# A change to a kernel

A Trainium2 kernel in raw Bass. Each change is traced through the code before it is run; then its result is given, and at the end why.

## The inputs

From the reference program:

~~~python
D_MODEL = 1024
BATCH = 1
SEQ = 256
DEPTH = 2
HEAD_DIM = 64
ATT_HEADS = D_MODEL // HEAD_DIM
ATT_WIDTH = ATT_HEADS * HEAD_DIM
ROT_DIM = HEAD_DIM // 4
ROPE_THETA = 500000.0
DILATED_PATTERNS = ((128, 1), (512, 4), (2048, 16))
MAX_REACH = 2048
Q_BLOCK = 128
SSM_WIDTH = D_MODEL // 2
SSM_GROUP = 16
SSM_GROUPS = SSM_WIDTH // SSM_GROUP
SSM_STATE = 64
POOL_WIDTH = 2 * D_MODEL
POOL_WINDOWS = (2, 4, 8, 16)
POOL_GROUP = POOL_WIDTH // len(POOL_WINDOWS)
EVEN_IN = 4 * ATT_WIDTH + 2 * SSM_WIDTH
EVEN_OUT = ATT_WIDTH + SSM_WIDTH
ODD_IN = 2 * POOL_WIDTH
N_EVEN = (DEPTH + 1) // 2
N_ODD = DEPTH // 2
RMS_EPS = 1e-6
RET_HEAD_DIM = 128
RET_WIDTH = D_MODEL // 2
RET_HEADS = RET_WIDTH // RET_HEAD_DIM
HGRN_HEAD_DIM = 128
HGRN_WIDTH = D_MODEL - RET_WIDTH
HGRN_HEADS = HGRN_WIDTH // HGRN_HEAD_DIM
MIX_WIDTH = RET_WIDTH + HGRN_WIDTH
IN_WIDTHS = [RET_WIDTH] * 4 + [HGRN_WIDTH] * 5
IN_COLS = sum(IN_WIDTHS)
RET_CHUNK = 128
HGRN_CHUNK = 64
ROPE_BASE = 10000.0
def setup_inputs(seed=0):
    out = dict(first_inputs(seed))
    for name, value in second_inputs(seed + 1).items():
        if name != "x":
            out[name + "_2"] = value
    return out
def setup_inputs(seed=0):
    import zlib
    import numpy as np
    out = dict(_drawn_inputs(seed))
    spreads = {}
    factors = {'ssm_a_re': 8.0,
     'ssm_glu_b': 5.917,
     'norm1_g_2': 2.822,
     'ret_norm_g_2': 6.363,
     'hgrn_norm_g_2': 6.573,
     'lower_bounds_2': 8.0,
     'norm2_g_2': 4.292,
     'final_norm_g_2': 2.832}
    for name, (base, spread) in spreads.items():
        noise = np.random.default_rng([zlib.crc32(name.encode()), seed]).standard_normal(out[name].shape)
        drawn = base * np.exp(spread * noise) if base else spread * noise
        out[name] = __import__('jax').numpy.asarray(drawn.astype(out[name].dtype))
    for name, factor in factors.items():
        out[name] = (out[name] * factor).astype(out[name].dtype)
    return out
~~~

## The kernel

This version passes the check below. Parts that the changes do not touch are left out, as marked.

~~~python
from contextlib import ExitStack
import math
from itertools import product
import numpy as np
import concourse.bass as bass
from concourse import mybir
F32 = mybir.dt.float32
F32R = mybir.dt.float32r
U8 = mybir.dt.uint8
ALU = mybir.AluOpType
ACT = mybir.ActivationFunctionType
X = mybir.AxisListType.X
P = 128
S = 256
D = 1024
NT = S // P
# ... lines 17 to 25 left out
RH, RD = 4, 128
LEVELS = 8
NE, CAP, FF = 16, 32, 1024
# ... lines 29 to 33 left out
ONCE, HALVED = WHEEL, WHEEL + 1
# ... lines 35 to 66 left out
    mult = (d <= 128).astype(float) + ((d % 4 == 0) & (d <= 512)) + ((d % 16 == 0) & (d <= 2048))
# ... lines 68 to 107 left out
        self.eng, self.sem, self.n = eng, sem, 0
# ... lines 109 to 116 left out
def build(nc, a, out):
    with ExitStack() as ctx:
        def sb(name, shape, dt=F32):
            return ctx.enter_context(nc.sbuf_tensor(name, shape, dt))
        def sem(name):
            return ctx.enter_context(nc.semaphore(name))
# ... lines 123 to 125 left out
        with ExitStack() as names:
            ring, xs, board = [names.enter_context(nc.sbuf_tensor(n, shape, F32)) for n, shape in shared]
# ... lines 128 to 132 left out
        row = row_half[:, 0:D]
# ... lines 134 to 136 left out
        ssq = sb("ssq", [P, NT])
        std = sb("std", [P, NT])
        rstd = sb("rstd", [P, NT])
        DP = [ctx.enter_context(nc.psum_tensor(f"dense{i}", [P, 2, 512], F32)) for i in range(2)]
        WB = [ctx.enter_context(nc.psum_tensor(f"bank{i}", [P, 512], F32)) for i in range(4)]
# ... lines 142 to 178 left out
        rtmp = sb("rtmp", [P, 512])
# ... lines 180 to 183 left out
        eps = sb("eps", [P, 1])
# ... lines 185 to 236 left out
        at = [0]
# ... lines 238 to 250 left out
        wselT = next_area("p (i s) -> p i s", i=NT, s=P)
        sgate = next_area("p (n) -> p n", n=256)
        hid = next_area("p (m b) -> p m b", m=P, b=2)
        hidT = next_area("p (b c) -> p b c", b=2, c=P)
        ye = next_area("p (n) -> p n", n=256)
# ... lines 256 to 263 left out
        stat = sb("stat", [P, 8, 8])
# ... lines 265 to 284 left out
        FIRST2, OUT2, MOE = [], [], []
# ... lines 286 to 296 left out
        unit_done = sem("unit_done")
# ... lines 298 to 331 left out
        def slot_mem(s):
            return ring[:, s, :] if s < RING else board[:, EXTRA_AT + (s - RING) * SLOT:EXTRA_AT + (s - RING + 1) * SLOT]
# ... lines 334 to 353 left out
        row_in = sem("row_in")
        act_own, dve_own, pool_own = sem("act_own"), sem("dve_own"), sem("pool_own")
        x_ready = sem("x_ready")
        x_half = sem("x_half")
        std_ready = sem("std_ready")
# ... lines 359 to 442 left out
        ge_ps = sem("ge_ps")
        ge_sb = sem("ge_sb")
        xe_ps = sem("xe_ps")
        xe_sb = sem("xe_sb")
        gt_sb = sem("gt_sb")
        sg_sb = sem("sg_sb")
        hid_sb = sem("hid_sb")
# ... lines 450 to 460 stand in the diff
        mix_sb = sem("mix_sb")
        LV = 3 + 2 * (LEVELS - 1)
        PICKED = range(1, LEVELS - 2)
        PLAIN = [0, LEVELS - 2, LEVELS - 1, LEVELS]
        LP = 2 * len(PLAIN)
        block = ctx.enter_context(nc.Block())
        @block.sync
        def _(sp):
            sp.dma_start(vec[:], a["vectors"]).then_inc(vec_in, 16)
            for i in range(NT):
                sp.dma_start(x[:, i, :], a["x"][0][i * P:(i + 1) * P, :]).then_inc(x_in[i], 16)
            sp.dma_start(con[:, 0:P], a["constants"][:, 0:P]).then_inc(small_in, 16)
            src, _, _ = units[0]
            for k, landed_half in ((0, first_half), (4, landed[slot_no[0]])):
                sp.dma_start(slot_of(0)[:, k:k + 4], src[:, k:k + 4]).then_inc(landed_half, 16)
            def load(u):
                src, k, n = units[u]
                if free_at(place[u]):
                    sp.wait_ge(unit_done, free_at(place[u]))
                sp.dma_start(slot_of(u), src).then_inc(landed[slot_no[u]], 16)
            load(1)
            sp.dma_start(con[:, P:NCON], a["constants"][:, P:NCON]).then_inc(rest_in, 16)
            for u in range(2, FIRST2[0]):
                load(u)
            for l in range(2):
# ... lines 486 to 488 left out
                down = a["w_down_2"][l].rearrange("e (z p r) n -> e p z r n", z=2, r=4)
                def load_moe(e, j, turn=None):
                    u = MOE[l] + j
                    s = slot_no[u]
                    if turn is not None:
                        sp.wait_ge(unit_done, turn * (6 * TURN_E) + (u - WHEEL + 1))
                    elif j > HALVED:
                        sp.wait_ge(unit_done, u - (WHEEL if j - HALVED > WHEEL else WHEEL + 2) + 1)
                    elif s >= RING:
                        if s == RING:
                            sp.wait_ge(gm_sb, 4 * (l + 1))
                        sp.wait_ge(*((unit_done, OUT2[l] + 1), (rp_ps, RH * (l + 1)), (ho_ps, l + 1), (lg_ps, l + 1))[s - RING])
                    else:
                        sp.wait_ge(unit_done, free_at(place[u]))
                    j = j % 6
                    if j < 4:
                        src = halves[j % 2][bass.ds(e, 1), :, 4 * (j // 2):4 * (j // 2) + 4, :]
# ... lines 506 to 513 stand in the diff
                        src = down[bass.ds(e, 1), :, j - 4, :, :].rearrange("o p r n -> (o p) r n")
                        dst = slot_mem(s).rearrange("p (r n) -> p r n", r=4)
                    sp.dma_start(dst, src).then_inc(landed[s], 16)
                def load_half(n, last_use):
                    sp.wait_ge(*last_use)
                    src = down[HALVED // 6, :, 0, 2 * n:2 * n + 2, :].rearrange("p b n -> p (b n)")
                    sp.dma_start(half_mem[n], src).then_inc(half_in[n], 16)
                load_moe(0, 2)
                for u in range(OUT2[l], MOE[l]):
# ... lines 523 to 525 left out
                for j in range(6 * (HEAD_E + TURN_E)):
                    if j not in (2, 3, HALVED):
                        load_moe(j // 6, j)
                    if j == ONCE:
                        load_half(1, (lg_exp, 2 * (l + 1)))
                with sp.Fori(1, TURNS) as turn:
                    for j in range(6 * HEAD_E, 6 * (HEAD_E + TURN_E)):
# ... lines 533 to 542 stand in the diff
        def _(gp):
            own = Chain(gp, pool_own)
            g = nc.gpsimd
            g.memset(rtmp[:, 0:P], 0.0).then_inc(still_set, 1)
            gp.wait_ge(x_in[0], 16)
            gp.dma_start(b_rows, a["ssm_b"].rearrange("p (c f n) -> p c f n", c=4, f=2)).then_inc(bmat_in, 16)
            lo, hi = VEC["ssm_d"]
            for i in range(SL):
                gp.dma_start(skip[32 * i:32 * i + 32, :].rearrange("p (j c) -> p j c", j=4),
                             a["vectors"][:, lo:hi].rearrange("(j m) c -> m j c", j=4)).then_inc(skip_in, 16)
            gp.wait_ge(xt_ps, 4)
            gp.wait_ge(landed[slot_no[1]], 16)
            gp.dma_start(cmat, a["ssm_c"].rearrange("p (f t m) -> p f t m", f=2, t=SSM_TILES)).then_inc(cmat_in, 16)
            gp.wait_ge(rest_in, 16)
            for w, t in enumerate((q_tok, k_tok)):
                gp.wait_ge(dense_out, 3 + 2 * w)
                hv = t.rearrange("p i (h c) -> p i h c", c=HD)
                for i in range(NT):
# ... lines 561 to 563 left out
                    t4 = [rtmp[:, n * P:(n + 1) * P].rearrange("p (h c) -> p h c", c=8) for n in range(4)]
# ... lines 565 to 569 left out
                    g.tensor_tensor(x2, t4[2], t4[3], ALU.add).then_inc(rope_done, 1)
                    gp.wait_ge(rope_done, 4 * w + 2 * i + 2)
            for n in range(HEADS // 2):
                gp.wait_ge(summed, n + 1)
# ... lines 574 to 577 left out
                if n == 3:
                    gp.wait_ge(ssm_done, 1)
                    gp.dma_start(row[:], a["post_norm"][0:1, :].partition_broadcast(P)).then_inc(row_in, 16)
                    own.link(g.tensor_copy(gs_hi, gsT))
                    g.tensor_tensor(gs_lo, gsT, gs_hi.bitcast(F32), ALU.subtract).then_inc(gs_lo_done, 1)
            gp.wait_ge(pv_done, HEADS // 2)
            gp.dma_start(poolm, a["pool_mat"]).then_inc(pool_in, 16)
            gp.wait_ge(x_ready, 2)
            gp.dma_start(row[:], a["post_norm"][1:2, :].partition_broadcast(P)).then_inc(row_in, 16)
            gp.wait_ge(x_ready, 4)
            n_rot = 0
            for l in range(2):
                for w, t in enumerate((rq_tok, rk_tok)):
                    gp.wait_ge(dense_out, 26 + 11 * l + (1, 8)[w])
                    hv = t.rearrange("p i (h c) -> p i h c", c=RD)
                    for i in range(NT):
# ... lines 594 to 596 left out
                        t4 = [row[:, n * 256:(n + 1) * 256].rearrange("p (h c) -> p h c", c=64) for n in range(4)]
# ... lines 598 to 602 left out
                        g.tensor_tensor(x2, t4[2], t4[3], ALU.add).then_inc(rot_done, 1)
                        n_rot += 2
                        gp.wait_ge(rot_done, n_rot)
                gp.wait_ge(sel_ready, l + 1)
                with gp.Fori(0, NE) as e:
                    gp.wait_ge(csel_sb, e + (NE * l + 1))
                    gp.wait_ge(gt_ps, e + ((NE + 1) * l + 1))
                    for i in range(NT):
                        g.tensor_tensor(wsel[:, i], csel[:, i:i + 1, :].to_broadcast([P, 4, CAP]),
                                        aff[:, i, bass.ds(e, 1)].unsqueeze(2).to_broadcast([P, 4, CAP]),
                                        ALU.mult).then_inc(wsel_sb, 1)
# ... lines 614 to 619 stand in the diff
            s = nc.scalar
            def load_sqrt():
                own.link(s.activation(warm[:], eps[:], ACT.Sqrt))
            def rms(i, src):
                own.link(s.activation(xs[:, i, :], src, ACT.Square, accum_out=ssq[:, i:i + 1]))
                s.activation(std[:, i:i + 1], ssq[:, i:i + 1], ACT.Sqrt, scale=1.0 / D, bias=eps[:]).then_inc(std_ready, 1)
            def norm_between(last, k):
                load_sqrt()
                at = 2 * (k - 1)
                dense_rms = lambda i: rms_halves(i, DP[i], (half_ps, at + i + 1), (tile0_ps, k) if i == 0 else (unit_done, last + 1))
                sum_rms = lambda i: rms_halves(i, x[:, i, :].rearrange("p (b n) -> p b n", b=2), (sum_half, at + i + 1),
                                               (x_ready, at + i + 1))
# ... lines 632 to 639 left out
            def rms_halves(i, of, first, second):
                act.wait_ge(*first)
                own.link(s.activation(xs[:, i, 0:512], of[:, 0, :], ACT.Square, accum_out=stat[:, 7, 0:1]))
                own.go(s.activation(stat[:, 7, 1:2], stat[:, 7, 0:1], ACT.Identity, scale=1.0 / D, bias=eps[:]))
                act.wait_ge(*second)
                own.link(s.activation(xs[:, i, 512:1024], of[:, 1, :], ACT.Square, accum_out=ssq[:, i:i + 1]))
                s.activation(std[:, i:i + 1], ssq[:, i:i + 1], ACT.Sqrt, scale=1.0 / D, bias=stat[:, 7, 1:2]).then_inc(std_ready, 1)
            def gain_high(i, at):
                for half in range(2):
                    c = slice(4 * half, 4 * half + 4)
                    act.wait_ge(gained, 2 * (at + i) + half + 1)
                    s.activation(xT_r[:, c, i * P:(i + 1) * P], xs[:].rearrange("p i (c s) -> p c i s", c=DC)[:, c, i, :],
                                 ACT.Copy).then_inc(gain_hi, 1)
            def tok_out(u, dst, lo, scale=1.0, d=None):
                act.wait_ge(unit_done, u + 1)
                s.activation(dst[:, :, lo:lo + 512], DP[u % 2 if d is None else d][:], ACT.Copy, scale=scale).then_inc(dense_out, 1)
            def t_out(u, dst, c0, func=ACT.Copy, d=None):
                act.wait_ge(unit_done, u + 1)
# ... lines 658 to 673 left out
            s.activation(small[:, 8:10, :], small[:, 8:10, :], ACT.Sin, scale=TURN).then_inc(tiny, 1)
            act.wait_ge(xT_ready, 4)
            s.activation(x0_hi, xT[:], ACT.Copy).then_inc(x_hi_done, 1)
            for k in range(2):
                act.wait_ge(bmat_ps, 1)
                s.activation(bmat[:, 8 * k:8 * k + 8].rearrange("p t f m -> p (t f m)"), WB[k][:], ACT.Copy).then_inc(bmat_sb, 1)
            def sincos(c):
                act.wait_ge(frac_ready, 2)
                angle = cs[:, :, 4 * SB * c:4 * SB * (c + 1)]
                s.activation(angle, angle, ACT.Sin, scale=TURN).then_inc(cs_ready, 1)
            def blocks_in(j):
                act.wait_ge(u_ps, 1)
                s.activation(u_blocks.rearrange("p (c j) b -> p j c b", j=4)[:, j],
                             WB[j][:, 0:S].rearrange("p (c b) -> p c b", c=4), ACT.Copy).then_inc(u_sb, 1)
            def bpow_transposed(k):
                act.wait_ge(bt_ps, k + 1)
                both = bass.AP(tensor=cs.tensor, offset=B_AT + 2 * k * P, ap=[[BOARD, P], [2048, 2], [P, 2], [1, P]])
                s.activation(both, WB[2 + k % 2][:].rearrange("p (f t n) -> p f t n", f=2, t=2), ACT.Copy).then_inc(bt_sb, 1)
# ... lines 692 to 695 left out
            def tokens_out(i):
                act.wait_ge(yt_ps, 1)
                s.activation(yg.rearrange("p c (b i) -> p i c b", i=SL)[:, i],
                             WB[i][:, 0:S].rearrange("p (c b) -> p c b", c=4), ACT.Copy).then_inc(yg_ready, 1)
            def exps(n):
                for h in (2 * n, 2 * n + 1):
                    act.wait_ge(sc_max, 2 * h + 2)
                    e = esc[n % 2][:, h % 2]
                    s.activation(e[:, 0:1, :], e[:, 0:1, :], ACT.Exp, scale=-1.0, bias=nmax[:, h, 0:1],
                                 accum_out=esum[:, h, 0:1]).then_inc(sc_exp, 1)
                    s.activation(e[:, 1:3, :], e[:, 1:3, :], ACT.Exp, scale=-1.0, bias=nmax[:, h, 1:2],
                                 accum_out=esum[:, h, 1:2]).then_inc(sc_exp, 1)
            def high_part(u):
                act.wait_ge(landed[slot_no[u]], 16 * count_in[u])
                if high_place[u] > place[u] and free_at(high_place[u]):
                    act.wait_ge(unit_done, free_at(high_place[u]))
                s.activation(slot_of(u, True)[0], slot_of(u), ACT.Copy).then_inc(hi_done, 1)
            def high_half(u, half):
                if half == 0:
                    act.wait_ge(landed[slot_no[u]], 16 * count_in[u])
                    act.wait_ge(unit_done, free_at(high_place[u]))
                k = slice(4 * half, 4 * half + 4)
                s.activation(slot_of(u, True)[0][:, k], slot_of(u)[:, k], ACT.Copy).then_inc((hi_half, hi_done)[half], 1)
# ... lines 719 to 722 left out
            act.wait_ge(unit_done, 1)
            s.activation(u_steps, DP[0][:].rearrange("p z (c b i) -> p (z c) i b", c=2, i=SL), ACT.Copy).then_inc(dense_out, 1)
# ... lines 725 to 750 left out
            for b in range(8):
                act.wait_ge(qk_ps, b + 1)
                dst = (qT if b < 4 else kT)[:, 2 * (b % 4):2 * (b % 4) + 2, :]
                s.activation(dst, WB[b % 4][:].rearrange("p (c s) -> p c s", c=2), ACT.Copy).then_inc(qk_sb, 1)
                if b == 4:
                    s.activation(yg_hi, yg, ACT.Copy).then_inc(yg_hi_done, 1)
# ... lines 757 to 762 left out
            act.wait_ge(unit_done, 9)
            for c in range(4):
                s.activation(sg[:, c, :], DP[0][:, c // 2, (c % 2) * S:(c % 2 + 1) * S], ACT.Sigmoid,
                             bias=vc("glu_b", c)).then_inc(dense_out, 1)
# ... lines 767 to 779 left out
            def pool_high(g):
                act.wait_ge(mixed, g + 1)
                s.activation(mix_hi[:, 4 * g:4 * g + 4, :], u_rows[g % 2][:, :, PAD:PAD + S], ACT.Copy).then_inc(mix_sb, 1)
# ... lines 783 to 785 left out
            for b in range(2):
                act.wait_ge(mix_ps, b + 1)
                s.activation(mix_hi[:, 12 + 2 * b:14 + 2 * b, :], WB[b][:].rearrange("p (c s) -> p c s", c=2),
                             ACT.Copy).then_inc(mix_sb, 1)
# ... lines 790 to 806 left out
            for g, more in enumerate(((24, 25), (26,), (27,), ())):
# ... lines 808 to 810 left out
                s.activation(g_hi[:, 4 * g:4 * g + 4, :], gT[:, 4 * g:4 * g + 4, :], ACT.Copy).then_inc(g_hi_done, 1)
# ... lines 812 to 828 left out
            s.activation(lbt[:, 2, :], lbt[:, 0, :], ACT.Sigmoid, scale=-1.0).then_inc(lb_sig, 1)
            for l in range(2):
                u = FIRST2[l]
                if l:
                    high_part(u + 1)
                    for i in range(NT):
                        for half in range(2):
                            c = slice(4 * half, 4 * half + 4)
                            act.wait_ge(full_ready, 2 * i + half + 1)
                            s.activation(xT_r[:, c, i * P:(i + 1) * P], xs[:].rearrange("p i (c s) -> p c i s", c=DC)[:, c, i, :],
                                         ACT.Copy).then_inc(full_hi, 1)
# ... lines 840 to 843 left out
                for d in range(2):
                    high_part(u + 4 + d)
                    act.wait_ge(unit_done, u + d + 3)
                    z = DP[d][:].rearrange("p b (c s) -> p (b c) s", c=2)
                    s.activation(decays[:, 1 - d], z, ACT.Sigmoid).then_inc(dense_out, 1)
                    s.activation(k2[:, d], z, ACT.Sigmoid, scale=-1.0).then_inc(dense_out, 1)
                def mixed_keys(n):
# ... lines 851 to 855 left out
                    s.activation(kmix[n % 2].rearrange("p (m r n) -> p m r n", r=2, n=half),
                                 bass.AP(tensor=q2.tensor, offset=K2_AT, ap=dims), ACT.Copy).then_inc(km_ready, 1)
                def plain(n):
# ... lines 859 to 861 left out
                    for tl in range(NT):
                        src = WB[2 * (n % 2) + tl][:].rearrange("p (h t) -> p h t", h=RH)
                        if n in (0, LEVELS):
                            s.activation((cross if n else pairs)[:, tl], src, ACT.Copy).then_inc(lv_plain, 1)
                            continue
                        half = 1 << (n - 1)
                        for at in range(0, P, half):
                            rows, other = slice(at, at + half), slice(at ^ half, (at ^ half) + half)
# ... lines 870 to 888 left out
                for j in range(NT):
                    own.link(s.activation(rtmp[:], WB[2 + j][:], ACT.Square, scale=RD ** -0.5,
                                          accum_out=stat[:, 0, j:j + 1]))
                s.activation(stat[:, 1, 0:2], stat[:, 0, 0:2], ACT.Sqrt, scale=1.0 / 512, bias=eps[:]).then_inc(head_std, 1)
                tok_out(u + 6, rv_tok, 0, d=0)
                for w, t in enumerate((rqT, rkT)):
                    act.wait_ge(rt_ps, 2 * l + w + 1)
                    for b in range(2):
                        s.activation(t[:, 2 * b:2 * b + 2, :], WB[b][:].rearrange("p (c s) -> p c s", c=2),
                                     ACT.Copy).then_inc(rt_sb, 1)
# ... lines 899 to 903 left out
                for j in range(NT):
                    for h in range(RH):
                        own.link(s.activation(rtmp[:, 0:P], WB[2 + j][:, h * P:(h + 1) * P], ACT.Square,
                                              accum_out=stat[:, 2, 4 * j + h:4 * j + h + 1]))
                t_out(u + 8, rgT, 0, ACT.Silu, d=0)
                s.activation(stat[:, 3, :], stat[:, 2, :], ACT.Sqrt, scale=1.0 / RD, bias=eps[:]).then_inc(head_std, 1)
                load_sqrt()
                for i in range(NT):
                    act.wait_ge(x_ready, 5 + 6 * l + i)
                    rms(i, x[:, i, :])
                own.link(s.activation(warm[:], eps[:], ACT.Exp))
                act.wait_ge(lg_max, l + 1)
                for i in range(NT):
                    s.activation(affe[:, i, :], WB[0][:, NE * i:NE * i + NE], ACT.Exp, scale=rstd[:, i:i + 1],
                                 bias=stat[:, 5, i:i + 1], accum_out=stat[:, 6, i:i + 1]).then_inc(lg_exp, 1)
                with act.Fori(0, NE) as e:
                    act.wait_ge(unit_done, e * 6 + (MOE[l] + 4))
                    s.activation(sgate, WB[0][:, 0:256], ACT.Silu).then_inc(sg_sb, 1)
                    act.wait_ge(gt_ps, e + ((NE + 1) * l + 2))
                    s.activation(wselT, WB[1][:, 256:512].rearrange("p (i s) -> p i s", i=NT), ACT.Copy).then_inc(gt_sb, 1)
# ... lines 924 to 932 stand in the diff
            v = nc.vector
            tt, ts, stt = v.tensor_tensor, v.tensor_scalar, v.scalar_tensor_tensor
            v.memset(eps[:], EPS).then_inc(eps_set, 1)
            count = {"std": 0, "xt": 0, "hi": 0}
            def inverse(i):
# ... lines 938 to 945 stand in the diff
            def gain_out(i, name):
                for half in range(2):
                    count["xt"] += 1
                    dve.wait_ge(xt_ps, count["xt"])
                    g = vc(name)[:, 4 * half:4 * half + 4].unsqueeze(2).to_broadcast([P, 4, P])
                    tt(xT[:, 4 * half:4 * half + 4, i * P:(i + 1) * P],
                       WB[2 * i + half][:].rearrange("p (c s) -> p c s", c=4), g, ALU.mult).then_inc(xT_ready, 1)
            def gain_rows(i, name):
                for half in range(2):
                    count["xt"] += 1
                    dve.wait_ge(xt_ps, count["xt"])
                    c = slice(4 * half, 4 * half + 4)
                    tt(xs[:].rearrange("p i (c s) -> p c i s", c=DC)[:, c, i, :],
                       WB[2 * i + half][:].rearrange("p (c s) -> p c s", c=4),
                       vc(name)[:, c].unsqueeze(2).to_broadcast([P, 4, P]), ALU.mult).then_inc(gained, 1)
            def gain_low(i, low):
                for half in range(2):
                    count["hi"] += 1
                    dve.wait_ge(gain_hi, count["hi"])
                    c = slice(4 * half, 4 * half + 4)
                    tt(low[:, c, i, :], xs[:].rearrange("p i (c s) -> p c i s", c=DC)[:, c, i, :],
                       xT_r[:, c, i * P:(i + 1) * P].bitcast(F32), ALU.subtract).then_inc(xT_ready, 1)
            def add_rows(i, k):
                inverse(i)
                for b in range(2):
                    half = slice(512 * b, 512 * b + 512)
                    ins = stt(xs[:, i, half], DP[i][:, b, :], rstd[:, i:i + 1], row[:, half], ALU.mult, ALU.mult)
# ... lines 973 to 977 left out
                    tt(x[:, i, half], x[:, i, half], xs[:, i, half], ALU.add).then_inc((sum_half, x_ready)[b], 1)
            def norm_between(name):
                dve.wait_ge(row_in, 16)
                add_rows(0, 1)
                dve.wait_ge(x_ready, 1)
# ... lines 983 to 987 left out
                dve.wait_ge(x_ready, 2)
# ... lines 989 to 1033 left out
            def states(c):
# ... lines 1035 to 1056 left out
                tt(st[:, 1, :], by_cos[:, 1, :], by_sin[:, 0, :], ALU.add).then_inc(state_ready, 1)
# ... lines 1058 to 1081 left out
            v.memset(stat[:, 7, 0:1], 0.0).then_inc(bpow_ready, 1)
# ... lines 1083 to 1106 left out
            v.memset(stat[:, 7, 0:1], 0.0).then_inc(cpow_ready, 1)
            def whole_block(t):
# ... lines 1109 to 1111 left out
                stt(within[t], ident, skip[:, 4 * (t % 4) + t // 4:4 * (t % 4) + t // 4 + 1], WB[2 + t // 4 % 2][:, P * (t % 4):P * (t % 4) + P], ALU.mult,
                    ALU.add).then_inc(within_sb, 1)
# ... lines 1114 to 1157 left out
            def largest(n):
                dve.wait_ge(sc_ps, n + 1)
                e = esc[n % 2]
                for h in range(2):
                    v.tensor_tensor_reduce(e[:, h, 0, :], WB[h][:, 0:P], am[:, 0:P], -1.0, -MASKED,
                                           ALU.add, ALU.min, nmax[:, 2 * n + h, 0:1]).then_inc(sc_max, 1)
# ... lines 1164 to 1166 left out
            def invert(n):
                dve.wait_ge(sc_exp, 4 * n + 4)
                v.reciprocal(erec[:, 2 * n:2 * n + 2, :], esum[:, 2 * n:2 * n + 2, :]).then_inc(summed, 1)
# ... lines 1170 to 1206 left out
            def pool(g):
# ... lines 1208 to 1210 left out
                src = u_g
                for k in range(g + 1):
                    dst = sums[k % 2]
                    own.link(tt(dst[:, :, here], src[:, :, here], src[:, :, PAD - (1 << k):PAD + S - (1 << k)], ALU.add))
                    src = dst
                first = src[:, :, PAD:PAD + 8]
                own.link(tt(first, first, cn("pool_fix")[:, 8 * g:8 * g + 8].unsqueeze(1).to_broadcast([P, 4, 8]), ALU.mult))
                stt(u_g[:, :, here], src[:, :, here], 1.0 / w, u_g[:, :, here], ALU.mult, ALU.subtract).then_inc(mixed, 1)
# ... lines 1219 to 1247 left out
            for g, more in enumerate(((24, 25), (), (26,), ())):
                for u in more:
                    low_part(u)
                dve.wait_ge(unit_done, 23 + g)
# ... lines 1252 to 1260 left out
            dve.wait_ge(row_in, 32)
            for i in range(NT):
# ... lines 1263 to 1265 left out
                dve.wait_ge(x_ready, 3 + i)
# ... lines 1267 to 1278 left out
            for l in range(2):
# ... lines 1280 to 1283 left out
                for d in range(2):
# ... lines 1285 to 1292 left out
                    if d == 1:
                        tt(kdiag, k2[:, 0], k2[:, 1], ALU.add).then_inc(lv_ready, 1)
# ... lines 1295 to 1297 left out
                def pick(n):
                    dve.wait_ge(lv_ps, 9 * l + n + 1)
                    for tl in range(NT):
                        src = WB[2 * (n % 2) + tl][:].rearrange("p (h t) -> p h t", h=RH)
                        m = masks[:, n:n + 1, :].to_broadcast([P, RH, P])
                        v.copy_predicated(pairs[:, tl], m, src).then_inc(lv_sb, 1)
# ... lines 1304 to 1368 left out
                for j in range(NT):
                    tt(mix[:, j, 0:512].rearrange("p (h n) -> p h n", h=RH), WB[2 + j][:].rearrange("p (h n) -> p h n", h=RH),
                       stat[:, 3, 4 * j:4 * j + 4].unsqueeze(2).to_broadcast([P, RH, P]), ALU.mult).then_inc(mix_tok, 1)
# ... lines 1372 to 1374 left out
                def add_half(i, b):
                    half = slice(512 * b, 512 * b + 512)
                    tt(x[:, i, half], x[:, i, half], DP[i][:, b, :], ALU.add).then_inc((x_half, x_ready)[b], 1)
# ... lines 1378 to 1385 left out
                dve.wait_ge(unit_done, MOE[l])
# ... lines 1387 to 1391 left out
                stt(stat[:, 5, 0:2], stat[:, 4, 0:2], -1.0, rstd[:], ALU.mult, ALU.mult).then_inc(lg_max, 1)
                dve.wait_ge(lg_exp, 2 * (l + 1))
                own.link(v.reciprocal(stat[:, 6, 2:4], stat[:, 6, 0:2]))
                tt(aff, affe, stat[:, 6, 2:4].unsqueeze(2).to_broadcast([P, NT, NE]), ALU.mult).then_inc(aff_sb, 1)
# ... lines 1396 to 1408 left out
                tt(cselr, csel, rstd[:].unsqueeze(2).to_broadcast([P, NT, CAP]), ALU.mult).then_inc(csel_sb, 1)
# ... lines 1410 to 1421 left out
                def expert_out(e):
                    dve.wait_ge(unit_done, e * 6 + (MOE[l] + 6))
                    v.tensor_copy(ye, WB[3][:, 0:256]).then_inc(ye_sb, 1)
                def choose(e):
                    dve.wait_ge(wsel_sb, e * 2 + 2 * NE * l)
                    for i in range(NT):
                        stt(cselr[:, i, :], cn("slots"), slot[:, i, bass.ds(e, 1)], rstd[:, i:i + 1].to_broadcast([P, CAP]),
# ... lines 1429 to 1435 left out
                with dve.Fori(0, NE - 2) as e:
                    hidden(e)
                    chosen_rows(e + 1)
                    expert_out(e)
                    expert_input(e + 1)
                    choose(e + 2)
                hidden(NE - 2)
                chosen_rows(NE - 1)
# ... lines 1444 to 1461 stand in the diff
                            c = slice(4 * half, 4 * half + 4)
                            tt(rows_of(c, i), WB[2 * i + half][:].rearrange("p (c s) -> p c s", c=4),
                               vc("n1_1")[:, c].unsqueeze(2).to_broadcast([P, 4, P]), ALU.mult).then_inc(full_ready, 1)
                    low_part(FIRST2[1] + 1)
                    dve.wait_ge(full_ready, 4)
                    for i in range(NT):
                        for half in range(2):
                            c = slice(4 * half, 4 * half + 4)
# ... lines 1470 to 1484 stand in the diff
            def arrived(u):
                if u in SPLIT:
                    pe.wait_ge(lo_done, vector_lows(u))
                else:
                    pe.wait_ge(landed[slot_no[u]], 16 * count_in[u])
            def ahead(slots, n):
# ... lines 1491 to 1493 left out
            def products(o, x_parts, y_parts, start, stop):
                mm(o, x_parts[0], y_parts[0], start=start, stop=False)
                mm(o, x_parts[0], y_parts[1], start=False, stop=False)
                return mm(o, x_parts[1], y_parts[0], start=False, stop=stop)
            def busy(o, rounds, w=ident):
                for _ in range(rounds):
                    mm(o[:, 0:P], w, w, start=True, stop=True)
            def token_unit(u, act_T, d, slots=()):
# ... lines 1502 to 1504 left out
                for i in range(NT):
                    for k in range(nk):
# ... lines 1507 to 1511 left out
                        else:
                            last = mm(d[:, i, :], act_T[:, k, i, :], w[:, k, :], start=k == 0, stop=k == nk - 1)
                last.then_inc(unit_done, 1)
            def opening_unit(u, low, d, hi_at):
                w = slot_of(u, True)
                arrived(u)
                for i in range(NT):
                    busy(d[:, i, :], ((5, 7), (0, 4))[hi_at // 4][i])
                    rows = slice(i * P, (i + 1) * P)
# ... lines 1521 to 1531 left out
                last.then_inc(unit_done, 1)
            def t_unit(u, act_T, d, slots=()):
# ... lines 1534 to 1547 left out
                last.then_inc(unit_done, 1)
            def rows_unit(u, act_T, first, last_unit, slots=(), late=(), tiles=(0, 1), halfway=None, done=True):
# ... lines 1550 to 1570 left out
                if done:
                    last.then_inc(unit_done, 1)
            count = {"xs": 0, "xT": 0, "full": 0}
            def transpose_x(i):
                transpose_rows(xs, i)
            def transpose_rows(rows, i):
                for half in range(2):
                    if rows is xs:
                        count["xs"] += 1
                        pe.wait_ge(xs_ready, count["xs"])
# ... lines 1581 to 1584 left out
            def tile_in_xT():
                count["xT"] += 2
                pe.wait_ge(xT_ready, count["xT"])
# ... lines 1588 to 1648 left out
            def outputs(c):
# ... lines 1650 to 1655 left out
                for t in tiles_of(c):
                    o, at = WB[2 + c % 2][:, SB * (t % 4):SB * (t % 4) + SB], SB * (t % 4)
                    mm(o, within[t], u_blocks[:, t, :], start=True, stop=False, skip_group_check=True)
                    for f in range(2):
                        last = mm(o[:, 1:SB], cpow[f][:, t, :], state[c % 2][:, f, at:at + SB - 1], start=False, stop=f == 1,
                                  skip_group_check=True)
# ... lines 1662 to 1672 left out
            def qk_transposes(b):
                src = q_tok if b < 4 else k_tok
# ... lines 1675 to 1702 left out
            def values(n):
                pe.wait_ge(et_sb, 2 * n + 2)
                for i, j, k, start, stop in ((0, 0, 0, True, True), (1, 0, 1, True, False), (1, 1, 2, False, True)):
                    for h in range(2):
                        r, at = slice(64 * h, 64 * h + 64), (2 * n + h) * HD
                        last = mm(WB[2 + i][r, 3 * P:4 * P], v_tok[:, j, at:at + HD], escT[:, h, k, :], start=start, stop=stop,
                                  skip_group_check=True)
# ... lines 1710 to 1791 left out
            for l in range(2):
                u, DO = FIRST2[l], 26 + 11 * l
                def full_rows():
                    count["full"] += 2
                    pe.wait_ge(full_ready, count["full"])
                def full_half():
                    count["full"] += 1
                    pe.wait_ge(full_ready, count["full"])
# ... lines 1800 to 1873 left out
                def rows_half(i, half):
                    pe.wait_ge((x_half, x_ready)[half], ((1 + 2 * l, 5 + 6 * l)[half]) + i)
# ... lines 1876 to 1881 left out
                def logits(i, half):
                    count["xT"] += 1
                    pe.wait_ge(xT_ready, count["xT"])
# ... lines 1885 to 1930 left out
                yb = [DP[r // 2][:, r % 2, :] for r in range(4)]
                def zero(rounds):
                    for _ in range(rounds):
                        for r in range(4):
                            last = mm(yb[r], zeros[:, 0:P], zeros, start=True, stop=True)
# ... lines 1936 to 1946 left out
                def gather(e):
                    pe.wait_ge(csel_sb, e + (NE * l + 1))
                    for i in range(NT):
                        for q in range(4):
                            last = mm(WB[3][32 * q:32 * q + 32, 256:512].rearrange("p (b m) -> p b m", b=2), cselr[:, i, :],
                                      x[:, i, :].rearrange("p (m q b) -> p q b m", q=4, b=2)[:, q], start=i == 0,
                                      stop=i == 1, skip_group_check=True)
                    last.then_inc(ge_ps, 1)
                def gathered(e):
                    pe.wait_ge(ge_sb, e + (NE * l + 1))
# ... lines 1957 to 1962 stand in the diff
                        s = slot_no[MOE[l] + j0 + j]
                        had = 16 * count_in[MOE[l] + j0 + j]
                        pe.wait_ge(landed[s], had if turn is None else turn * (16 * (6 * TURN_E // WHEEL)) + had)
                        return slot_mem(s)
                    pe.wait_ge(xe_sb, one)
                    for j in range(4):
                        w = in_place(j)
                        for k in range(4):
                            for q in range(4):
                                o = WB[0][32 * q:32 * q + 32, 256 * (j % 2):256 * (j % 2) + 256]
                                cols = w[:, k * D + FF // 2 * (q // 2):k * D + FF // 2 * (q // 2) + FF // 2]
                                last = mm(o.rearrange("p (m b) -> p m b", b=2), xeT[:, 4 * (j // 2) + k, :],
                                          cols.rearrange("p (m r b) -> p r m b", r=2, b=2)[:, q % 2],
                                          start=j == 0 and k == 0, stop=j >= 2 and k == 3, skip_group_check=True)
                        last.then_inc(unit_done, 1)
                    if more:
                        gather(e + 1)
                    pe.wait_ge(wsel_sb, e * 2 + (2 * NE * l + 2))
                    for i in range(NT):
                        last = tr(WB[1][:, 256 + i * P:256 + (i + 1) * P], wsel[:, i].rearrange("p q c -> p (q c)"), ident)
                    last.then_inc(gt_ps, 1)
                    pe.wait_ge(hid_sb, one)
                    for b in range(2):
                        last = tr(WB[2][:, b * P:(b + 1) * P], hid[:, :, b], ident)
                    last.then_inc(ht_ps, 1)
# ... lines 1988 to 1994 stand in the diff
                            for b in range(2):
# ... lines 1996 to 2003 stand in the diff
                                              (half_mem[qq] if halves else w)[:, at:at + 256], start=q == 0 and b == 0, stop=q == 3 and b == 1,
# ... lines 2005 to 2020 stand in the diff
                    expert(e, 6 * e)
                with pe.Fori(0, TURNS) as turn:
                    for r in range(HEAD_E, HEAD_E + TURN_E):
                        expert(turn * TURN_E + r, 6 * r, turn)
                for e in range(HEAD_E + TURN_E * TURNS, NE):
                    expert(e, 6 * e, more=e + 1 < NE)
_WEIGHTS = ["x", "post_norm", "even_w_in", "ssm_glu_w", "even_w_out", "odd_w_in", "pool_w", "odd_w_out", "w_in_2",
            "w_out_2", "w_router_2", "w_gate_2", "w_up_2", "w_down_2", "final_norm_g_2"]
def layout(inputs):
    g = {k: np.asarray(v) for k, v in inputs.items()}
    cols = lambda v: v.reshape(-1, P).T
    states = lambda v: v.reshape(SSM_TILES, P).T
    n2p = lambda v: v.reshape(P, DC)
    parts = {"pre0": cols(g["pre_norm"][0]), "pre1": cols(g["pre_norm"][1]),
             "pscale": cols(g["pool_scale"][0]), "glu_b": cols(g["ssm_glu_b"][0]), "ssm_d": cols(g["ssm_d"][0]),
             "lb0": cols(g["lower_bounds_2"][0]), "lb1": cols(g["lower_bounds_2"][1]),
             "a_re": states(g["ssm_a_re"][0]), "a_im": states(g["ssm_a_im"][0]),
             "log_dt": states(np.repeat(g["ssm_log_dt"][0], SSM_N))}
    for l in range(2):
        parts[f"n1_{l}"] = cols(g["norm1_g_2"][l])
        parts[f"n2_{l}"] = cols(g["norm2_g_2"][l])
        parts[f"n2p_{l}"] = n2p(g["norm2_g_2"][l])
        parts[f"ret_{l}"] = cols(g["ret_norm_g_2"][l])
        parts[f"hgrn_{l}"] = cols(g["hgrn_norm_g_2"][l])
# ... lines 2045 to 2070 left out
~~~

## The check

Each version is built for the chip and then run in the instruction-level simulator with its race detector on. The run must end, and the outputs must be finite and agree with the reference within bounds. A version can fail by a data race, a semaphore race, a deadlock, NaN or inf, wrong values, a read of memory that it has not written, or a refusal by the build. The simulator fills memory that was never written with NaN and refuses most reads of bytes that still belong to an earlier tile.

## Change 1, to the kernel above

~~~diff
--- before.py
+++ after.py
@@ -450,11 +450,17 @@
         ht_ps = sem("ht_ps")
         ht_sb = sem("ht_sb")
         ye_sb = sem("ye_sb")
-        sc_y = sem("sc_y")
         final_done = sem("final_done")
         half_in = [sem(f"half_in{n}") for n in range(2)]
         tail_in = [sem(f"tail_in{n}") for n in range(3)]
-        sc_first = sem("sc_first")
+        down_cols = sem("down_cols")
+        ye_cols = sem("ye_cols")
+        sc_cols = sem("sc_cols")
+        col_squares = sem("col_squares")
+        ssq_ready = sem("ssq_ready")
+        inverse_ready = sem("inverse_ready")
+        row_products = sem("row_products")
+        final_scaled = sem("final_scaled")
         mix_ps = sem("mix_ps")
         sums_clear = sem("sums_clear")
         mixed = sem("mixed")
@@ -506,8 +512,8 @@
                         src, dst = src.rearrange("o p k n -> (o p) k n"), slot_mem(s).rearrange("p (k n) -> p k n", k=4)
                     elif turn is None and e == NE - 1 and j == 5:
                         for n in range(4):
-                            src = down[e, :, 1, n, :]
-                            dst = slot_mem(s)[:, n * FF:(n + 1) * FF]
+                            src = down[e, :, 1, :, 256 * n:256 * n + 256]
+                            dst = slot_mem(s).rearrange("p (r n) -> p r n", r=4)[:, :, 256 * n:256 * n + 256]
                             sp.dma_start(dst, src).then_inc(tail_in[n - 1] if n else landed[s], 16)
                         return
                     else:
@@ -533,10 +539,10 @@
                         load_moe(turn * TURN_E + j // 6, j, turn)
                 for j in range(6 * (HEAD_E + TURN_E * TURNS), 6 * NE):
                     load_moe(j // 6, j)
-            for i in range(NT):
-                for b in range(2):
+            for b in range(2):
+                for i, scaled in ((1, final_scaled), (0, final_done)):
                     half = slice(512 * b, 512 * b + 512)
-                    sp.wait_ge(final_done, 2 * i + b + 1)
+                    sp.wait_ge(scaled, b + 1)
                     sp.dma_start(out[i * P:(i + 1) * P, half], xs[:, i, half]).then_inc(out_sent, 16)
             sp.wait_ge(out_sent, 16 * 2 * NT)
         @block.gpsimd
@@ -614,6 +620,11 @@
             gp.wait_ge(rot_done, n_rot)
             gp.wait_ge(unit_done, MOE[1] + HALVED + 1)
             gp.dma_start(row[:], a["final_norm_g_2"].rearrange("(o n) -> o n", o=1).partition_broadcast(P)).then_inc(row_in, 16)
+            gp.wait_ge(row_in, 48)
+            for r in range(4):
+                gp.wait_ge(x_ready, 12 + r + 1)
+                cols = slice(256 * r, 256 * r + 256)
+                g.tensor_tensor(xs[:, 1, cols], x[:, 1, cols], row[:, cols], ALU.mult).then_inc(row_products, 1)
         @block.scalar
         def _(act):
             own = Chain(act, act_own)
@@ -924,9 +935,20 @@
                     act.wait_ge(ht_ps, e + (NE * l + 1))
                     s.activation(hidT, WB[2][:, 0:256].rearrange("p (b c) -> p b c", b=2), ACT.Copy).then_inc(ht_sb, 1)
                 load_sqrt()
-                for i in range(NT):
-                    at = 6 + 6 * l + 2 * i
-                    rms_halves(i, x[:, i, :].rearrange("p (b n) -> p b n", b=2), (x_ready, at + 1), (x_ready, at + 2))
+                for r in range(4):
+                    act.wait_ge(x_ready, 6 + 6 * l + r + 1)
+                    if r:
+                        act.wait_ge(col_squares, 8 * l + 2 * r)
+                    for i in range(NT):
+                        s.activation(rtmp[:, 256 * i:256 * i + 256], x[:, i, 256 * r:256 * r + 256], ACT.Square,
+                                     accum_out=stat[:, 2, 4 * i + r:4 * i + r + 1]).then_inc(col_squares, 1)
+                act.wait_ge(ssq_ready, l + 1)
+                s.activation(std[:], ssq[:], ACT.Sqrt, scale=1.0 / D, bias=eps[:]).then_inc(std_ready, 1)
+            act.wait_ge(row_products, 4)
+            act.wait_ge(inverse_ready, 2)
+            for b in range(2):
+                half = slice(512 * b, 512 * b + 512)
+                s.activation(xs[:, 1, half], xs[:, 1, half], ACT.Copy, scale=rstd[:, 1:2]).then_inc(final_scaled, 1)
         @block.vector
         def _(dve):
             own = Chain(dve, dve_own)
@@ -938,8 +960,9 @@
                 count["std"] += 1
                 dve.wait_ge(std_ready, count["std"])
                 own.link(v.reciprocal(rstd[:, i:i + 1], std[:, i:i + 1]))
-            def normalise(i):
-                inverse(i)
+            def normalise(i, inverted=False):
+                if not inverted:
+                    inverse(i)
                 for b in range(2):
                     half = slice(512 * b, 512 * b + 512)
                     ts(xs[:, i, half], x[:, i, half], rstd[:, i:i + 1], None, ALU.mult).then_inc(xs_ready, 1)
@@ -1444,18 +1467,31 @@
                 expert_out(NE - 2)
                 expert_input(NE - 1)
                 hidden(NE - 1)
-                expert_out(NE - 1)
-                for i in range(NT):
-                    for b in range(2):
-                        dve.wait_ge(*((sc_y, NE * (l + 1)) if i + b else (sc_first, l + 1)))
-                        tt(x[:, i, 512 * b:512 * b + 512].rearrange("p (r n) -> p r n", r=2),
-                           x[:, i, 512 * b:512 * b + 512].rearrange("p (r n) -> p r n", r=2),
-                           DP[b][:, :, 256 * i:256 * i + 256], ALU.add).then_inc(x_ready, 1)
+                def last_rows(r):
+                    dve.wait_ge(*((unit_done, MOE[l] + 6 * NE) if r == 3 else (down_cols, 3 * l + r + 1)))
+                    rows = slice(32 * r, 32 * r + 32)
+                    v.tensor_copy(ye[rows, :], WB[3][rows, 0:256]).then_inc(ye_cols, 1)
+                def add_columns(r):
+                    dve.wait_ge(sc_cols, 4 * l + r + 1)
+                    cols = slice(256 * r, 256 * r + 256)
+                    tt(x[:, :, cols], x[:, :, cols], DP[r // 2][:, r % 2, :].rearrange("p (i n) -> p i n", i=NT),
+                       ALU.add).then_inc(x_ready, 1)
+                last_rows(0)
+                for r in range(1, 4):
+                    last_rows(r)
+                    add_columns(r - 1)
+                add_columns(3)
+                dve.wait_ge(col_squares, 8 * (l + 1))
+                v.tensor_reduce(ssq[:], stat[:, 2, :].rearrange("p (i r) -> p i r", i=NT), X, ALU.add).then_inc(ssq_ready, 1)
+                count["std"] += 1
+                dve.wait_ge(std_ready, count["std"])
+                v.reciprocal(rstd[:], std[:]).then_inc(inverse_ready, 1)
+                dve.wait_ge(inverse_ready, l + 1)
+                dve.wait_ge(x_ready, 10 + 6 * l)
                 if l == 0:
                     rows_of = lambda c, i: xs[:].rearrange("p i (c s) -> p c i s", c=DC)[:, c, i, :]
                     for i in range(NT):
-                        dve.wait_ge(x_ready, 8 + 2 * i)
-                        normalise(i)
+                        normalise(i, True)
                         for half in range(2):
                             count["xt"] += 1
                             dve.wait_ge(xt_ps, count["xt"])
@@ -1470,15 +1506,10 @@
                             dve.wait_ge(full_hi, 2 * i + half + 1)
                             tt(x_lo2[:, c, i, :], rows_of(c, i), xT_r[:, c, i * P:(i + 1) * P].bitcast(F32),
                                ALU.subtract).then_inc(xT_ready, 1)
-                else:
-                    dve.wait_ge(x_ready, 16)
             dve.wait_ge(row_in, 48)
-            for i in range(NT):
-                inverse(i)
-                for b in range(2):
-                    half = slice(512 * b, 512 * b + 512)
-                    stt(xs[:, i, half], x[:, i, half], rstd[:, i:i + 1], row[:, half], ALU.mult,
-                        ALU.mult).then_inc(final_done, 1)
+            for b in range(2):
+                half = slice(512 * b, 512 * b + 512)
+                stt(xs[:, 0, half], x[:, 0, half], rstd[:, 0:1], row[:, half], ALU.mult, ALU.mult).then_inc(final_done, 1)
         @block.tensor
         def _(pe):
             mm, tr = nc.tensor.matmul, nc.tensor.transpose
@@ -1957,6 +1988,27 @@
                     for b in range(2):
                         last = tr(WB[1][:, b * P:(b + 1) * P], xe[:, b, :], ident)
                     last.then_inc(xe_ps, 1)
+                def last_columns(w):
+                    def scatter(r):
+                        pe.wait_ge(ye_cols, 4 * l + r + 1)
+                        rows = slice(32 * r, 32 * r + 32)
+                        for i in range(NT):
+                            last = mm(yb[r][:, 256 * i:256 * i + 256], wselT[rows, i, :], ye[rows, :], start=False,
+                                      stop=False, skip_group_check=True)
+                        last.then_inc(sc_cols, 1)
+                    for r in range(4):
+                        if r:
+                            pe.wait_ge(tail_in[r - 1], 16 * (l + 1))
+                        for qq in range(2):
+                            for b in range(2):
+                                at = (2 * qq + b) * FF + 256 * r
+                                q = 2 + qq
+                                last = mm(WB[3][32 * r:32 * r + 32, 0:256], hidT[:, b, 32 * q:32 * q + 32], w[:, at:at + 256],
+                                          start=False, stop=qq + b == 2, skip_group_check=True)
+                        last.then_inc(down_cols if r < 3 else unit_done, 1)
+                        if r:
+                            scatter(r - 1)
+                    scatter(3)
                 def expert(e, j0, turn=None, more=True):
                     one = e + (NE * l + 1)
                     def in_place(j):
@@ -1988,7 +2040,7 @@
                     pe.wait_ge(ht_sb, one)
                     if more:
                         pe.wait_ge(ge_sb, one + 1)
-                    for j in range(2):
+                    for j in range(2 if more else 1):
                         halves = turn is None and j0 + 4 + j == HALVED
                         w = None if halves else in_place(4 + j)
                         for qq in range(2):
@@ -1996,8 +2048,6 @@
                                 q = 2 * j + qq
                                 if halves and b == 0:
                                     pe.wait_ge(half_in[qq], 16 * (l + 1))
-                                if not more and j == 1 and qq + b > 0:
-                                    pe.wait_ge(tail_in[2 * qq + b - 1], 16 * (l + 1))
                                 for r in range(4):
                                     at = (0 if halves else qq * 2 * FF) + b * FF + 256 * r
                                     last = mm(WB[3][32 * r:32 * r + 32, 0:256], hidT[:, b, 32 * q:32 * q + 32],
@@ -2005,16 +2055,15 @@
                                               skip_group_check=True)
                         last.then_inc(unit_done, 1)
                     pe.wait_ge(gt_sb, one)
-                    if more:
-                        gathered(e + 1)
-                    pe.wait_ge(ye_sb, one)
-                    for i, r in product(range(NT), range(4)) if more else ((i, r) for r, i in product(range(4), range(NT))):
+                    if not more:
+                        last_columns(in_place(5))
+                        return
+                    gathered(e + 1)
+                    pe.wait_ge(ye_sb, e + ((NE - 1) * l + 1))
+                    for i, r in product(range(NT), range(4)):
                         rows = slice(32 * r, 32 * r + 32)
-                        last = mm(yb[r][:, 256 * i:256 * i + 256], wselT[rows, i, :], ye[rows, :], start=False,
-                                  stop=False, skip_group_check=True)
-                        if not more and (i, r) == (1, 1):
-                            last.then_inc(sc_first, 1)
-                    last.then_inc(sc_y, 1)
+                        mm(yb[r][:, 256 * i:256 * i + 256], wselT[rows, i, :], ye[rows, :], start=False,
+                           stop=False, skip_group_check=True)
                 gather(0)
                 gathered(0)
                 for e in range(HEAD_E):
~~~

### Trace

**Step 1. Hunks in order.**
- Semaphores: `sc_y`, `sc_first` removed; eight added.
- SP tail load: the last expert's unit 5 goes from four row chunks to four 256-column chunks, still on `landed[s]` and `tail_in[0..2]`.
- SP output: half b, then i=1 on `final_scaled`, i=0 on `final_done`.
- GpSimd: four products x·row into `xs[:, 1]`.
- ScalarE: squares per 256 columns into `rtmp` and `stat[:, 2]`, one Sqrt for both tiles, final scaling of `xs[:, 1]`.
- VectorE: `normalise(i, inverted)`; the last expert evacuated by quadrant, `add_columns`, `tensor_reduce`, one reciprocal, final product for tile 0 only.
- TensorE: `last_columns`, `j` loop shortened for the last expert, `ye_sb` target changed.

**Step 2. Tail load.** Do bytes match the reader? `down[e, :, 1, :, 256n:256n+256]` is [128, 4, 256], and the destination view `[:, :, 256n:256n+256]` has the same shape. The reader takes `at = (2 * qq + b) * FF + 256 * r`: row block 2qq+b, columns 256r. Chunk r holds all four blocks of those columns. r=0 is covered by `in_place(5)` on `landed`, r=1..3 by `tail_in[r-1]` at 16(l+1). Each chunk is read only after its own semaphore.

**Step 3. PSUM accumulation.** The shortened loop runs j=0 with q=0,1. By the old form the group opens at q=0, b=0 in each quadrant r. `last_columns` adds q=2,3 with `start=False`, so the bits are set and it accumulates. The stop falls at qq=b=1. Four quarters of the contraction are summed, as before. The opener can clear bits in columns 256:512, but the last expert issues no further gather there.

**Step 4. VectorE reading WB[3] beside TensorE writes.** Is this a bank conflict? `last_rows(r)` reads partitions 32r..32r+31 after `down_cols` 3l+r+1 (r=0: 1, r=1: 2; l=1, r=2: 6). TensorE is then writing quadrant r+1 or later. The Trainium skill's PSUM page says different quadrants of one bank may be accessed at once, and TensorE does not return to quadrant r in this expert. For r=3 the wait is `unit_done` = MOE+96: the j=0..3 passes give 4, the down pass 1, and r==3 the sixth. No conflict remains.

**Step 5. `ye` and scatter.** Could `ye` be overwritten while expert 14's scatter reads it? The first `down_cols` increment follows that scatter on TensorE; the tensor-engine page says matmuls complete in program order. `scatter(r)` waits `ye_cols` 4l+r+1. It reads `wselT` after `gt_sb`. Row tile r writes only bank `yb[r]`, so no two row tiles share a bank.

**Step 6. Lockstep walk.** TensorE: down 0, down 1, scatter 0 (needs ye_cols 1), down 2, scatter 1, down 3, scatter 2, scatter 3. VectorE: rows 0, rows 1, add 0 (needs sc_cols 1), rows 2, add 1, rows 3, add 2, add 3. Rows 1 needs down 1, issued before scatter 0; rows 3 needs down 3, issued before scatter 2. There is no cycle.

**Step 7. `ye_sb`.** `expert_out` now runs for e=0..14: fifteen increments per layer. The wait is e+15l+1: l=0 gives 1..15, l=1 gives 16..30. Both agree, inside the runtime loops too.

**Step 8. `add_columns`.** `DP[r//2][:, r%2, :]` is `yb[r]`, viewed [128, 2, 256] with i outer, matching `yb[r][:, 256i:...]`. `sc_cols` 4l+r+1 follows every earlier write to that bank on TensorE; later scatters use other banks. Gathers reading x are earlier on the same TensorE queue, so writing x is ordered.

**Step 9. Squares.** `x_ready` stands at 6 before layer 0's adds and 12 before layer 1's. ScalarE waits 7..10 and 13..16; GpSimd waits 13..16; the later VectorE wait is 10 or 16. For `rtmp` reuse, r=1 waits `col_squares` 8l+2 and r=3 waits 8l+6, so both earlier squares have finished. At r=0 the previous `rtmp` writers were linked squares, and between layers VectorE's wait for 8 followed by `ssq_ready` orders it.

**Step 10. Norm chain.** `stat[:, 2, 4i+r]` viewed (i r) reduces to [128, 2], the shape of `ssq`. VectorE waits 8(l+1), ScalarE waits `ssq_ready`, and one Sqrt gives one `std_ready`, matched by `count["std"] += 1`. The reciprocal is followed by a wait on `inverse_ready` l+1 before rstd is used as a scalar. That closes the stale-scalar hazard that the vector page warns about. `normalise(i, True)` skips the second inverse. Next-layer squares into `stat[:, 2]` come after ScalarE waited `ssq_ready`, so after the reduce read it.

**Step 11. Final output.** GpSimd waits `row_in` 48, the row's third load. It writes `xs[:, 1, cols]` while VectorE writes `xs[:, 0]`: disjoint. Are older users of `xs` done? The x_ready 13 increment lies behind `sc_cols`, hence behind the router transposes on TensorE and behind the later matmuls that read `xs` through `half_mem`. ScalarE waits `row_products` 4 and `inverse_ready` 2, then scales in place. SP waits `final_scaled` b+1 and `final_done` b+1, each incremented twice in order. x·g·rstd is the same product up to rounding.

**Step 12. Operand legality.** Copy takes `scale=rstd[:, 1:2]`. The ScalarE page allows a [128,1] pointer scale, and no pointer bias is given. The GpSimd operands are SBUF. All VectorE SBUF input pairs start in one quadrant. The new copies start at 0, 32, 64 and 96.

**Step 13. Removed semaphores.** The printed waits on `sc_y` and `sc_first` went with their increments; unseen lines cannot be judged. WB[3] before the next layer is guarded by `ye_cols` 4. DP reads finish before VectorE signals `xs_ready`; any filler matmuls before that would lie in lines left out. The semaphore total cannot be formed; the rise is six.

**Step 14. Weighing.** No fault follows from the printed lines. The riskiest new access is VectorE's read of WB[3] by quadrant beside TensorE, closed by `down_cols` per r and the separate quadrants. The next is the Copy with a pointer scale. The forecast is a pass.

Verdict before the run: it passes the check (chance of passing: 87 in 100).

### Result

The version passed the check. It also gave the right result on a Trainium2 chip.

## Why change 1 passed

A near version deadlocked:

~~~text
DeadlockException: Deadlock detected!
simulate(): machine quiescent with 39 timeline(s) still parked — deadlock:
  core 0 I-1534: parked on SemWait { wait: SyncWait { sync_type: semaphore, id: 110, ant_name: Some("unit_done"), wait_mode: sem_ge_reg, wait_value: None, wait_reg: Some("Activation_tmp_1531") }, receive_overhead_ns: 8 }
  core 0 I-2791: parked on SemWait { wait: SyncWait { sync_type: semaphore, id: 228, ant_name: Some("sg_sb"), wait_mode: sem_ge_reg, wait_value: None, wait_reg: Some("DVE_tmp_2788") }, receive_overhead_ns: 7 }
[cut]
~~~

From that version to this one:

~~~diff
--- before.py
+++ after.py
@@ -2060,5 +2060,5 @@
                         return
                     gathered(e + 1)
-                    pe.wait_ge(ye_sb, one)
+                    pe.wait_ge(ye_sb, e + ((NE - 1) * l + 1))
                     for i, r in product(range(NT), range(4)):
                         rows = slice(32 * r, 32 * r + 32)
~~~

The easiest break is the count of `ye_sb`. The change drops `expert_out(NE - 1)` and evacuates the last expert by `last_rows` on `ye_cols`, so `expert_out` adds 15 to `ye_sb` per layer, not 16. The kept wait is `pe.wait_ge(ye_sb, e + ((NE - 1) * l + 1))`: 1..15 in layer 0 and 16..30 in layer 1, which the increments reach exactly.

The near version waits for `one = e + (NE * l + 1)`. Layer 0 still fits with 1..15. In layer 1 expert 0 waits for 17, while its own `expert_out(0)` brings `ye_sb` only to 16. The 17th needs `expert_out(1)`, which waits for `unit_done` of expert 1, and TensorE issues that only after this wait.

The message fits: ScalarE (I-1534) is parked on `unit_done` and VectorE (I-2791) on `sg_sb`, which ScalarE raises only after its `unit_done` wait. Both use register values, as in the expert loops. The TensorE line is cut, so that it is parked on `ye_sb` in layer 1 is likely; the one-line difference supports it. The rule, a wait must not exceed the increments that can precede it, comes from the code.

The trace in hindsight. Step 7 decided it: "fifteen increments per layer" and the targets 1..15 and 16..30 recount correctly, and the layer 1 targets 16..30 are exactly what the near version lacks. Yet step 14 ranked the quadrant read of WB[3] as riskiest and left this count out.



Step 11's "hence behind the router transposes on TensorE", part of step 9's starting value of `x_ready`, and step 13's remark on DP filler rest partly on left-out lines. The passing run leaves no deadlock or reported race there in the simulator. The separate chip run, with the right result, supports the quadrant reads beside TensorE writes and the Copy with a pointer scale.

To carry over. When a change moves the last trip of a loop onto another semaphore, recount the old semaphore's increments per outer pass and check every wait target that carries a per-pass stride, above all on the second pass.
